# A change to a kernel

A Trainium2 kernel in Tile. Each change is traced through the code before it is run; then its result is given, and at the end why.

## The inputs

From the reference program:

~~~python
D_MODEL = 1024
BATCH = 1
SEQ = 512
DEPTH = 2
CTX_LEN = 256
GRID_W = 64
EPS = 1e-6
F_GROUPS = 4
F_GROUP_DIM = D_MODEL // 16
F_WIDTH = F_GROUPS * F_GROUP_DIM
M_HEADS = 4
M_HEAD_DIM = D_MODEL // 16
M_WIDTH = M_HEADS * M_HEAD_DIM
M_CONV_W = 3
M_CHUNK = 128
M_GATES = 2 * 2 * M_HEADS
A_HEADS = 8
A_NOPE = D_MODEL // 16
A_ROPE = D_MODEL // 32
A_V = D_MODEL // 16
A_WIDTH = A_HEADS * A_V
Q_LORA = 3 * D_MODEL // 8
KV_LORA = D_MODEL // 4
ROPE_BASE = 10000.0
Q_BLOCK = 128
D_MIX = F_WIDTH + M_WIDTH + A_WIDTH
IN_SIZES = (F_WIDTH, 2 * M_WIDTH, M_WIDTH, M_WIDTH, M_GATES, Q_LORA, KV_LORA, A_ROPE)
IN_COLS = sum(IN_SIZES)
N_EXPERTS = 16
EC_FACTOR = 2
EXPERT_FF = D_MODEL
kernel_name = "hybrid_fnet_mlstm_mla_ec_diffusion"
_drawn_inputs = setup_inputs
def setup_inputs(seed: int = 0) -> dict:
    key = jax.random.key(seed)
    ks = jax.random.split(key, 24)
    nrm = lambda k, shape, s: jax.random.normal(k, shape, jnp.float32) * s
    L, D = DEPTH, D_MODEL
    return {
        "x": nrm(ks[0], (BATCH, SEQ, D), 1.0),
        "c": nrm(ks[1], (BATCH, D), 1.0),
        "ctx": nrm(ks[2], (BATCH, CTX_LEN, D), 1.0),
        "c_ctx": nrm(ks[3], (D,), 1.0),
        "ada_w": nrm(ks[4], (L, D, 6 * D), 0.5 * D ** -0.5),
        "ada_b": nrm(ks[5], (L, 6 * D), 0.01),
        "norm1_g": 1.0 + nrm(ks[6], (L, D), 0.05),
        "norm2_g": 1.0 + nrm(ks[7], (L, D), 0.05),
        "w_in": nrm(ks[8], (L, D, IN_COLS), D ** -0.5),
        "m_conv_w": nrm(ks[9], (L, M_CONV_W, 2 * M_WIDTH), M_CONV_W ** -0.5),
        "m_conv_b": nrm(ks[10], (L, 2 * M_WIDTH), 0.01),
        "m_ib": nrm(ks[11], (L, 2, M_HEADS), 0.1),
        "m_fb": 3.0 + nrm(ks[12], (L, 2, M_HEADS), 0.5),
        "m_norm_g": 1.0 + nrm(ks[13], (L, M_WIDTH), 0.05),
        "a_qnorm_g": 1.0 + nrm(ks[14], (L, Q_LORA), 0.05),
        "a_wq_up": nrm(ks[15], (L, Q_LORA, A_HEADS * (A_NOPE + A_ROPE)), Q_LORA ** -0.5),
        "a_kvnorm_g": 1.0 + nrm(ks[16], (L, KV_LORA), 0.05),
        "a_wkv_up": nrm(ks[17], (L, KV_LORA, A_HEADS * (A_NOPE + A_V)), KV_LORA ** -0.5),
        "w_out": nrm(ks[18], (L, D_MIX, D), D_MIX ** -0.5),
        "router_w": nrm(ks[19], (L, D, N_EXPERTS), D ** -0.5),
        "e_w_gate": nrm(ks[20], (L, N_EXPERTS, D, EXPERT_FF), D ** -0.5),
        "e_w_up": nrm(ks[21], (L, N_EXPERTS, D, EXPERT_FF), D ** -0.5),
        "e_w_down": nrm(ks[22], (L, N_EXPERTS, EXPERT_FF, D), EXPERT_FF ** -0.5),
        "final_g": 1.0 + nrm(ks[23], (D,), 0.05),
    }
def setup_inputs(seed=0):
    import zlib
    import numpy as np
    out = dict(_drawn_inputs(seed))
    spreads = {}
    factors = {'ctx': 3.354,
     'ada_b': 5.25,
     'norm1_g': 4.107,
     'norm2_g': 3.535,
     'm_conv_b': 8.0,
     'm_ib': 8.0,
     'm_norm_g': 7.721,
     'a_qnorm_g': 8.0,
     'a_kvnorm_g': 8.0}
    for name, (base, spread) in spreads.items():
        noise = np.random.default_rng([zlib.crc32(name.encode()), seed]).standard_normal(out[name].shape)
        drawn = base * np.exp(spread * noise) if base else spread * noise
        out[name] = __import__('jax').numpy.asarray(drawn.astype(out[name].dtype))
    for name, factor in factors.items():
        out[name] = (out[name] * factor).astype(out[name].dtype)
    return out
~~~

## The kernel

This version passes the check below. Parts that the changes do not touch are left out, as marked.

~~~python
import math
from contextlib import ExitStack
import numpy as np
import concourse.bass as bass
import concourse.tile as tile
from concourse import mybir
F = mybir.dt.float32
R = mybir.dt.float32r
U32 = mybir.dt.uint32
AF = mybir.ActivationFunctionType
OP = mybir.AluOpType
AX = mybir.AxisListType
L = 2
D = 1024
TX = 512
TC = 256
T = TX + TC
NT = T // 128
KD = D // 128
# ... lines 20 to 22 left out
CAP = CAPX + CAPC
SEGS = ((0, TX), (TX, TC))
EPS = 1e-6
BIG = 1e30
V_ADAB, V_N1, V_N2, V_CW, V_CB, V_QN, V_KVN, V_MN = 0, 48, 56, 64, 76, 80, 83, 85
V_IB, V_FB, V_LAYER = 87, 88, 89
# ... lines 29 to 42 stand in the diff
    gf = [g0 + d * 8 + 4 + h for d in range(2) for h in range(4)]
# ... lines 44 to 56 stand in the diff
    rsw = [64 + (j + 16) % 32 for j in range(32)]
# ... lines 58 to 69 stand in the diff
    v = np.zeros((128, NV), np.float32)
    for l in range(L):
        b = l * V_LAYER
# ... lines 73 to 88 left out
def _constants():
# ... lines 90 to 97 left out
    cm = np.ones((40, T), f32)
    cm[:, ::128] = 0.0
    o["cmask"] = cm
# ... lines 101 to 107 stand in the diff
    sp = np.zeros((128, 4, 128), f32)
    for d in range(2):
        for p in range(2):
# ... lines 111 to 124 left out
    cs, sn = np.cos(ang).astype(f32).T, np.sin(ang).astype(f32).T
# ... lines 126 to 140 left out
            ch[q, k, 0, q] = c64 * f
            ch[q, k, 1, q] = -s64 * f
            ch[q, k, 2, q] = s64 * f
# ... lines 144 to 156 stand in the diff
        self.XT = sb.tile([128, KD, T], F, name="XT")
        self.vec = sb.tile([128, NV], F, name="vec")
        nc.sync.dma_start(self.vec, io["vec"])
        self.ident = sb.tile([128, 128], F, name="ident")
        nc.sync.dma_start(self.ident, io["ident"])
        self.sel = sb.tile([128, 728], F, name="sel")
        nc.sync.dma_start(self.sel, io["sel"])
        self.ones = sb.tile([128, 128], F, name="ones")
        nc.vector.memset(self.ones, 1.0)
        self.eps = sb.tile([128, 1], F, name="eps")
        nc.vector.memset(self.eps, EPS)
# ... lines 168 to 174 stand in the diff
        return self.ps.tile([128, 1024], F, name="big", tag="big", bufs=3)
    def small(self):
        return self.ps.tile([128, 512], F, name="sm", tag="sm", bufs=2)
# ... lines 178 to 180 left out
    def mm(self, out, a, b, start, stop):
        self.nc.tensor.matmul(out, a, b, start=start, stop=stop)
    def tr(self, out, in_):
        p = in_.shape[0]
        self.nc.tensor.transpose(out, in_, self.ident[:p, :p])
    def low(self, out, x, h, eng=None):
        (eng or self.nc.vector).tensor_tensor(out=out, in0=x, in1=h.bitcast(F), op=OP.subtract)
    def copy(self, out, x):
        self.nc.scalar.activation(out, x, AF.Copy)
    def vslice(self, l, off, n=1):
        b = l * V_LAYER + off
        return self.vec[:, b:b + n]
# ... lines 193 to 200 left out
        nc.scalar.activation(r, t, AF.Exp, scale=-0.5)
        self.newton(r, v, t)
    def slot(self, dt=F, name="s3"):
        return self.s3.tile([128, T], dt, name=name, tag="s3", bufs=self.nslot)
# ... lines 205 to 215 left out
        ps = self.big()
# ... lines 217 to 221 left out
        return r
    def halves(self, x, w, name="hl"):
        h, lo = self.slot(R, name + "H"), self.slot(R, name + "L")
# ... lines 225 to 241 stand in the diff
            f, e = i == 0, i == len(ks) - 1
            for a, n in segs:
                self.mm(ps[:, a:a + n], wh(k), hh(k, a, n), f, False)
                self.mm(ps[:, a:a + n], wh(k), hl(k, a, n), False, False)
            for a, n in segs:
                self.mm(ps[:, a:a + n], wl(k), hh(k, a, n), False, e)
    def load_streams(self, pool):
        nc, io = self.nc, self.io
        for t in range(NT):
            xin = pool.tile([128, D], F, name="xin", tag="xin", bufs=6)
            nc.sync.dma_start(xin, io["x"][t * 128:(t + 1) * 128, :] if t < 4 else io["ctx"][(t - 4) * 128:(t - 3) * 128, :])
            for g in range(2):
# ... lines 254 to 256 left out
                dst = self.XT[:, 4 * g:4 * g + 4, t * 128:(t + 1) * 128]
                src = ps.rearrange("p (a b) -> p a b", b=128)
                if g == 0:
# ... lines 260 to 293 stand in the diff
        g = self.vslice(l, V_N2 if which else V_N1, 8)
        t = pool.tile([128, KD, 2], F, name="gain", tag="gain", bufs=1)
        nc.vector.tensor_scalar(t, sc, 1.0, None, op0=OP.add)
        nc.vector.tensor_tensor(out=t, in0=t, in1=g.unsqueeze(2).to_broadcast([128, KD, 2]), op=OP.mult)
        return t
    def attention(self, l):
        nc, io, tc = self.nc, self.io, self.tc
        ctxout = l < L - 1
        segs = SEGS if ctxout else SEGS[:1]
        hi = T if ctxout else TX
        nt = NT if ctxout else 4
        w = slice(0, hi)
        full = slice(0, T)
# ... lines 307 to 322 stand in the diff
            nc.sync.dma_start(masks.rearrange("p a b -> p (a b)"), io["masks"])
            hH, hL = [], []
            r = self.rstd_rows([self.XT[:, k, :] for k in range(KD)], SEGS, D)
            g = self.gain(mp, l, 0)
            for k in range(KD):
# ... lines 328 to 330 left out
                for s, (a, n) in enumerate(SEGS):
                    sh = self.mod[l][:, k, s:s + 1]
                    nc.vector.scalar_tensor_tensor(t1[:, a:a + n], self.XT[:, k, a:a + n], g[:, k, s:s + 1], r[:, a:a + n], op0=OP.mult, op1=OP.mult)
# ... lines 334 to 341 stand in the diff
            ps = group(MT_MISC, SEGS)
            gi, gf = self.slot(name="gi"), self.slot(name="gf")
# ... lines 344 to 352 left out
            for m in range(4):
# ... lines 354 to 362 left out
                nc.vector.tensor_scalar(ex, ex, 1.0, None, op0=OP.add)
                nc.vector.reciprocal(ex, ex)
# ... lines 365 to 371 stand in the diff
                    for k in range(KD):
                        wh, wl = parts[k // 4]
                        c = slice(k % 4 * 256, k % 4 * 256 + 256)
                        self.mm(ps, hH[k][:, sl], wh[:, c], k == 0, False)
# ... lines 376 to 431 stand in the diff
                at = lambda x: (lambda k: x[:, (4 * i + k) * 128:(4 * i + k + 1) * 128])
                self.mm3(ps, (at(wh), at(wl)), (lambda k, a, n: y[4 * g + k][0][:, a:a + n], lambda k, a, n: y[4 * g + k][1][:, a:a + n]), segs, list(range(4)))
# ... lines 434 to 436 left out
    def mlstm_rows(self, l, mp, gi, gf):
        nc = self.nc
        rw = lambda n: self.slot(name=n)[0:40, :]
        gi, gf = gi[0:40, :], gf[0:40, :]
# ... lines 441 to 446 left out
        nc.scalar.activation(e, e, AF.Exp, scale=-1.0)
        nc.scalar.activation(e, e, AF.Ln, bias=1.0)
        nc.vector.scalar_tensor_tensor(gf, gf, 0.0, e, op0=OP.min, op1=OP.subtract)
        b = rw("b")
        nc.vector.tensor_tensor_scan(b, cmask, gf, 0.0, op0=OP.mult, op1=OP.add)
# ... lines 452 to 464 left out
        def put(dst, q, src, func, scale):
            o = dst[0][q:q + 8, :]
            nc.scalar.activation(o[:, TX:T], src[0:8, 0:TC], func, scale=scale)
# ... lines 468 to 473 stand in the diff
        nc.sync.dma_start(Md[4:8, :], Mt[36:40, :])
        put(G, 0, gi, AF.Copy, 1.0)
        last = ch(M)[:, :, 127:128].to_broadcast([40, NT, 128])
# ... lines 477 to 482 stand in the diff
        put(G, 32, d1, AF.Exp, -1.0)
# ... lines 484 to 489 stand in the diff
        ps = self.small()
        for i in range(4):
# ... lines 492 to 494 left out
        GT = [self.slot(name="GT").rearrange("p (t c) -> p t c", c=256) for _ in range(2)]
        for t in range(NT):
            ps = self.small()
            for d in range(2):
# ... lines 499 to 504 stand in the diff
        order = ((4, 5, 0, 1, 2, 3), (5, 4, 3, 2, 1, 0))
        col = lambda t, d, q: GT[t // 3][:, t % 3, d * 128 + q * 32 + 4 * d:d * 128 + q * 32 + 4 * d + 4]
        C = mp.tile([128, 2, NT, 2, 130], F, name="C")
        nc.gpsimd.memset(C.rearrange("p a b c d -> p (a b c d)"), 0.0)
        for j in range(NT - 1):
            for d in range(2):
                t = order[d][j]
                kw = mp.tile([128, 4, 64], F, name="kw", tag="kw", bufs=3)
                nc.gpsimd.tensor_tensor(out=kw, in0=kt[t // 3][:, t % 3], in1=col(t, d, 2).unsqueeze(2).to_broadcast([128, 4, 64]), op=OP.mult)
                ps = self.small()
                for p in range(2):
                    self.mm(ps[:, p * 130:(p + 1) * 130], kw[:, 2 * p:2 * p + 2, :], va[:, t, 2 * p:2 * p + 2, :], True, True)
                for p in range(2):
                    for h in range(2):
                        r, c = slice(64 * h, 64 * h + 64), slice(65 * h, 65 * h + 65)
# ... lines 520 to 525 stand in the diff
            sl = slice(t * 128, (t + 1) * 128)
            S = self.big()
# ... lines 528 to 531 left out
            for d in range(2):
                j = order[d].index(t)
                mb = mp.tile([128, 4, 128], F, name="mb", tag="mb", bufs=2)
# ... lines 535 to 538 left out
                E = mp.tile([128, 512], F, name="E", tag="E", bufs=2)
# ... lines 540 to 549 left out
                nm = mp.tile([128, 4, 65], F, name="nm", tag="nm", bufs=2)
# ... lines 551 to 557 left out
                if d == 0:
                    nc.vector.tensor_tensor(out=hs[t], in0=nm[:, :, 0:64], in1=db, op=OP.mult)
# ... lines 560 to 565 stand in the diff
            nc.scalar.activation(sq, hs[t], AF.Square)
            nc.vector.tensor_reduce(out=ss[:, 0, 4 * t:4 * t + 4], in_=sq, axis=AX.X, op=OP.add)
# ... lines 568 to 579 left out
    def fourier(self, l, mp, fH, fL, y, segs):
        nc, io = self.nc, self.io
        dH, dL = [], []
        for k in range(4):
            raw = self.slot(name="draw")
            nc.sync.dma_start(raw[:, 0:520], io["dft"][:, 520 * k:520 * (k + 1)])
            h, lo = self.halves(raw, slice(0, 520), "dft")
            dH.append(h[:, 0:520].rearrange("p (f t) -> p f t", f=2))
            dL.append(lo[:, 0:520].rearrange("p (f t) -> p f t", f=2))
        raw = self.slot(name="craw")
        nc.sync.dma_start(raw, io["ch"])
        cH, cL = (x.rearrange("p (s b c) -> p s b c", s=2, b=3) for x in self.halves(raw, slice(0, T), "ch"))
        y[0], y[1] = [(self.slot(R, "yaH"), self.slot(R, "yaL")) for _ in range(2)]
        for s, (a, n) in enumerate(segs):
            step, w = (1, 258) if s == 0 else (2, 130)
            t0, nk = a // 128, n // 128
            for c in range(2):
                pH, pL = (self.slot(R, x)[:, 0:516].rearrange("p (f t) -> p f t", f=2) for x in ("pH", "pL"))
                for f in range(2):
                    ps = self.small()[:, 0:w]
                    for k in range(nk):
                        t = t0 + k
                        uh, ul = (x[t // 3][:, t % 3, c * 128:(c + 1) * 128] for x in (fH, fL))
                        th, tl = (x[k][:, f, 0:w * step:step] for x in (dH, dL))
                        self.mm(ps, uh, th, k == 0, False)
                        self.mm(ps, uh, tl, False, False)
                        self.mm(ps, ul, th, False, k == nk - 1)
                    self.copy(pH[:, f, 0:w], ps)
                    self.low(pL[:, f, 0:w], ps, pH[:, f, 0:w])
                half = n // 2
                for v in range(2):
                    ps = self.small()[:, 0:w]
                    for i, (f, tb) in enumerate(((0, 0), (1, 1 + v))):
                        self.mm(ps, cH[:, s, tb, :], pH[:, f, 0:w], i == 0, False)
                        self.mm(ps, cH[:, s, tb, :], pL[:, f, 0:w], False, False)
                        self.mm(ps, cL[:, s, tb, :], pH[:, f, 0:w], False, i == 1)
                    if v == 0:
                        src, lo, hi = ps[:, 0:half + 1], a, a + half + 1
                    else:
                        src, lo, hi = ps[:, half - 1:0:-1], a + half + 1, a + n
# ... lines 620 to 625 stand in the diff
        full = slice(0, T)
        with tc.tile_pool(name=f"ma{l}", bufs=1, side="right") as wp:
            rope = wp.tile([128, 2, T], F, name="rope")
# ... lines 629 to 635 left out
            nc.vector.tensor_tensor(out=krr[64:128, :], in0=krr[64:128, :], in1=rope[64:128, 0, :], op=OP.mult)
            ps = self.big()
# ... lines 638 to 644 stand in the diff
                sl = slice(t * 128, (t + 1) * 128)
                for k in range(2):
# ... lines 647 to 649 left out
                    self.mm(ps, nkv[k][1][:, sl], wh[:, c], False, k == 1)
                for h in range(8):
# ... lines 652 to 721 stand in the diff
        w = slice(0, segs[-1][0] + segs[-1][1])
        nt = w.stop // 128
        ps = self.big()
        for i in range(2):
            for g in range(4):
                k = 4 * i + g
                for a, n in segs:
                    self.mm(ps[32 * g:32 * g + 32, a:a + n], self.wr[:, l, k, :], hx[k][:, a:a + n], i == 0, i == 1)
        lg = self.slot(name="lg")
        self.copy(lg[:, w], ps[:, w])
        ps = self.small()
        for t in range(nt):
            self.mm(ps[:, t * 16:(t + 1) * 16], lg[:, t * 128:(t + 1) * 128], self.sel[:, 8:24], True, True)
        lv = ps[:, 0:nt * 16].rearrange("p (t e) -> p t e", e=16)
        sm = mp.tile([128, 3, NT], F, name="sm")
# ... lines 737 to 761 left out
        ps = self.small()
# ... lines 763 to 778 left out
    def moe(self, l):
        nc, io, tc = self.nc, self.io, self.tc
        ctxout = l < L - 1
        segs = SEGS if ctxout else SEGS[:1]
        cap = CAP if ctxout else CAPX
        w = slice(0, T if ctxout else TX)
        nt = NT if ctxout else 4
# ... lines 786 to 792 stand in the diff
                self.s3, self.nslot = hp, 16
                r = self.rstd_rows([self.XT[:, k, :] for k in range(KD)], segs, D)
                g = self.gain(mp, l, 1)
                hx = []
# ... lines 797 to 817 left out
            def turn(src, name):
                ps = self.big()
                for k in range(KD):
                    self.tr(ps[:, k * 128:k * 128 + cap], src[0:cap, k * 128:(k + 1) * 128])
                pv = ps.rearrange("p (k c) -> p k c", c=128)[:, :, 0:cap]
                h = ep.tile([128, KD, CAP], R, name=name + "H", tag=name + "H", bufs=2)
                lo = ep.tile([128, KD, CAP], R, name=name + "L", tag=name + "L", bufs=2)
                self.copy(h[:, :, 0:cap], pv)
                self.low(lo[:, :, 0:cap], pv, h[:, :, 0:cap])
                return h, lo
            def product(wname, e, x):
# ... lines 829 to 835 stand in the diff
                        self.mm(ps[0:cap, c], xl[:, k, 0:cap], wh[:, c], False, False)
                        self.mm(ps[0:cap, c], xh[:, k, 0:cap], wl[:, c], False, z)
# ... lines 838 to 880 left out
    def finish(self):
        nc, tc = self.nc, self.tc
        with tc.tile_pool(name="fin", bufs=1) as fp:
# ... lines 884 to 911 left out
    io = {k: nc.dram_tensor(f"in_{k}", a.shape, F, kind="ExternalInput").ap() for k, a in arrays.items()}
# ... lines 913 to 918 left out
~~~

## The check

Each version is built for the chip and then run in the instruction-level simulator with its race detector on. The run must end, and the outputs must be finite and agree with the reference within bounds. A version can fail by a data race, a semaphore race, a deadlock, NaN or inf, wrong values, a read of memory that it has not written, or a refusal by the build. The simulator fills memory that was never written with NaN and refuses most reads of bytes that still belong to an earlier tile. Tile gives a tile its slot at its first write; tiles of one tag take their slots in the order in which the code first writes them, while other ready work may be reordered; a deadlock over slots is found when the kernel is built. The race detector takes semaphore waits and drains, with what follows from them, as order. Queue order serves between TensorE's matmuls and transposes, except in the row-tile case below; on another engine it does not order a compute instruction's write after an earlier compute instruction's read, whatever the distance. It also counts as data races, when nothing orders them, two engines on one PSUM bank and 32-partition quadrant, reads included; two matmuls from different row tiles of one tiling mode into one bank and quadrant; and two Pool instructions in which different Q7 cores both read or both write the same 16 partitions, the cores being counted from each operand's start partition. A wait on an engine's compute instruction covers its earlier compute instructions. Most reads of SBUF or PSUM bytes last written under another tensor's name are refused, padding included.

## Change 1, to the kernel above

~~~diff
--- before.py
+++ after.py
@@ -29,14 +29,14 @@
 V_FG = L * V_LAYER
 V_C = V_FG + 8
 NV = V_C + 16
-MT_MISC, MT_QK, MT_CKV, MT_CQ, MT_O = 0, 1, 5, 7, 10
+MT_MISC, MT_QK, MT_O, MT_CKV, MT_CQ = 0, 1, 5, 7, 9
 NMT = 12
 def _layout(a):
     g = {k: np.ascontiguousarray(np.asarray(v)) for k, v in a.items()}
     o = {}
     o["x"] = g["x"][0]
     o["ctx"] = g["ctx"][0]
-    o["ada"] = g["ada_w"]
+    o["ada"] = g["ada_w"].reshape(L, KD, 128, 24, 256).transpose(0, 3, 2, 1, 4).reshape(L, 24, 128, 2048)
     w = g["w_in"]
     f0, qk0, v0, o0, g0, cq0, ckv0, kr0 = 0, 256, 768, 1024, 1280, 1296, 1680, 1936
     gi = [g0 + d * 8 + h for d in range(2) for h in range(4)]
@@ -44,13 +44,13 @@
     kr = [kr0 + j for j in range(32)]
     krs = [kr0 + (j + 16) % 32 for j in range(32)]
     cols = gi + kr[:24] + gf + kr[:24] + kr + krs
-    cols += list(range(qk0, qk0 + 512)) + list(range(ckv0, ckv0 + 256))
-    cols += list(range(cq0, cq0 + 384)) + list(range(o0, o0 + 256))
-    wt = w[:, :, cols].reshape(L, KD, 128, NMT, 128)
-    o["win"] = wt.transpose(0, 3, 2, 1, 4).reshape(L, NMT, 128, 1024)
+    cols += list(range(qk0, qk0 + 512)) + list(range(o0, o0 + 256))
+    cols += list(range(ckv0, ckv0 + 256)) + list(range(cq0, cq0 + 384))
+    wt = w[:, :, cols].reshape(L, KD, 128, NMT // 2, 2, 128)
+    o["win"] = wt.transpose(0, 3, 2, 4, 1, 5).reshape(L, NMT // 2, 128, 2048)
     cols = list(range(f0, f0 + 256)) + list(range(v0, v0 + 256))
-    wt = w[:, :, cols].reshape(L, 2, 4, 128, 2, 256)
-    o["winfv"] = wt.transpose(0, 4, 1, 3, 2, 5).reshape(L, 4, 128, 1024)
+    wt = w[:, :, cols].reshape(L, KD, 128, 2, 256)
+    o["winfv"] = wt.transpose(0, 3, 2, 1, 4).reshape(L, 2, 128, 2048)
     wq = g["a_wq_up"].reshape(L, 3, 128, 8, 96)
     nope = list(range(64))
     rope = [64 + j for j in range(32)]
@@ -58,12 +58,14 @@
     ev = wq[:, :, :, 0::2][..., nope + rope + rsw]
     od = wq[:, :, :, 1::2][..., rope + rsw + nope]
     wq = np.stack([ev, od], 4)
-    o["wq"] = wq.transpose(0, 3, 2, 4, 1, 5).reshape(L, 4, 128, 768)
+    wq = wq.reshape(L, 3, 128, 2, 2, 2, 128)
+    o["wq"] = wq.transpose(0, 3, 2, 4, 5, 1, 6).reshape(L, 2, 128, 1536)
     wkv = g["a_wkv_up"].reshape(L, 2, 128, 8, 128)
-    o["wk"] = wkv[..., :64].reshape(L, 2, 128, 4, 128).transpose(0, 2, 3, 1, 4).reshape(L, 128, 1024)
-    o["wv"] = wkv[..., 64:].transpose(0, 2, 1, 3, 4).reshape(L, 128, 1024)
-    wo = g["w_out"].reshape(L, 2, 4, 128, 4, 2, 128)
-    o["wout"] = wo.transpose(0, 1, 4, 3, 5, 2, 6).reshape(L, 2, 4, 128, 1024)
+    wk = wkv[..., :64].reshape(L, 2, 128, 4, 128).transpose(0, 2, 3, 1, 4).reshape(L, 128, 1024)
+    wv = wkv[..., 64:].transpose(0, 2, 1, 3, 4).reshape(L, 128, 1024)
+    o["wkv"] = np.concatenate([wv, wk], 2)
+    wo = g["w_out"].reshape(L, 2, 4, 128, 2, 4, 128)
+    o["wout"] = wo.transpose(0, 1, 4, 3, 5, 2, 6).reshape(L, 2, 2, 128, 2048)
     wr = g["router_w"].reshape(L, KD, 128, NE).transpose(2, 0, 1, 3)
     o["wr"] = np.concatenate([wr, wr], 3).reshape(128, L * KD * 32)
     o["eg"], o["eu"], o["ed"] = g["e_w_gate"], g["e_w_up"], g["e_w_down"]
@@ -101,7 +103,7 @@
     sel = np.zeros((128, 8), f32)
     for i in range(4):
         for j in range(2):
-            sel[32 * i + j, 2 * i + j] = 1.0
+            sel[32 * i + j, j] = 1.0
     s16 = np.zeros((128, 16), f32)
     for i in range(4):
         s16[32 * i + np.arange(16), np.arange(16)] = 1.0
@@ -144,13 +146,22 @@
     o["ch"] = ch.reshape(128, 768).astype(f32)
     o["iota"] = np.broadcast_to(np.arange(512, dtype=f32), (128, 512))
     return {k: np.ascontiguousarray(a) for k, a in o.items()}
+def weave(a, b):
+    done = [False, False]
+    while not all(done):
+        for i, g in enumerate((a, b)):
+            if not done[i]:
+                try:
+                    next(g)
+                except StopIteration:
+                    done[i] = True
 class _Kernel:
     def __init__(self, es, tc, io, out, dbg=None):
         self.es, self.tc, self.nc, self.io, self.out = es, tc, tc.nc, io, out
         self.dbg = dbg or {}
         self.nl = 0
         nc = self.nc
-        sb = self.pool("sb", 1)
+        sb = self.sb = self.pool("sb", 1)
         self.ps = es.enter_context(tc.tile_pool(name="ps", bufs=2, space=bass.MemoryType.PSUM))
         self.dram = es.enter_context(tc.tile_pool(name="dram", bufs=1, space=bass.MemoryType.DRAM))
         nc.scalar.preload_act_table_set("natural_log_exp_and_others")
@@ -168,7 +179,8 @@
         self.wr = sb.tile([128, L, KD, 32], F, name="wr")
         self.iota = sb.tile([128, 512], F, name="iota")
         self.mod = [sb.tile([128, 48, 2], F, name=f"mod{l}") for l in range(L)]
-        self.cs = sb.tile([128, KD, 2], F, name="cs")
+        self.cs = sb.tile([128, KD, 32], F, name="cs")
+        self.fillers = []
     def pool(self, name, bufs, **kw):
         return self.es.enter_context(self.tc.tile_pool(name=name, bufs=bufs, **kw))
     def big(self):
@@ -225,17 +237,21 @@
         self.copy(h[:, w], x[:, w])
         self.low(lo[:, w], x[:, w], h[:, w])
         return h, lo
-    def piece(self, src, n=1024):
-        raw = self.ring.tile([128, 1024], F, name="raw", tag="raw", bufs=self.nraw)
+    def piece(self, src, n=2048):
+        raw = self.ring.tile([128, 2048], F, name="raw", tag="raw", bufs=self.nraw)
         self.nc.sync.dma_start(raw[:, :n], src)
         return raw
-    def split(self, raw, n=1024, pool=None):
-        pool = pool or self.ring
-        h = pool.tile([128, 1024], R, name="wH", tag="wH", bufs=self.nhl)
-        lo = pool.tile([128, 1024], R, name="wL", tag="wL", bufs=self.nhl)
-        self.copy(h[:, :n], raw[:, :n])
-        self.low(lo[:, :n], raw[:, :n], h[:, :n])
+    def split(self, raw, eng=None):
+        n = raw.shape[1]
+        h = self.ring.tile([128, 1024], R, name="wH", tag="wH", bufs=self.nhl)
+        lo = self.ring.tile([128, 1024], R, name="wL", tag="wL", bufs=self.nhl)
+        self.copy(h[:, :n], raw)
+        self.low(lo[:, :n], raw, h[:, :n], eng)
         return h, lo
+    def fill(self, n=1):
+        for _ in range(n):
+            if self.fillers:
+                self.fillers.pop(0)()
     def mm3(self, ps, w, h, segs, ks):
         (wh, wl), (hh, hl) = w, h
         for i, k in enumerate(ks):
@@ -260,34 +276,28 @@
                     nc.vector.tensor_copy(dst, src)
                 else:
                     self.copy(dst, src)
-        c = self.vec[:, V_C:V_C + 16]
-        cs = self.cs.rearrange("p a b -> p (a b)")
+        c = self.vec[:, V_C:V_C + 16].rearrange("p (k s) -> p k s", s=2)
+        nc.vector.memset(self.cs.rearrange("p a b -> p (a b)"), 0.0)
+        cs = self.cs[:, :, 0:2]
         nc.scalar.activation(cs, c, AF.Exp, scale=-1.0)
         nc.vector.tensor_scalar(cs, cs, 1.0, None, op0=OP.add)
         nc.vector.reciprocal(cs, cs)
         nc.vector.tensor_tensor(out=cs, in0=cs, in1=c, op=OP.mult)
-    def ada(self, l, third):
+    def ada(self, l, j):
         nc = self.nc
+        raw = self.piece(self.io["ada"][l, j])
         ps = self.small()
-        mrow = self.slot(name="mrow")[:, 0:512]
-        nc.gpsimd.memset(mrow, 0.0)
-        for k in range(KD):
-            for j in range(2):
-                c0 = 2048 * third + 1024 * j
-                raw = self.piece(self.io["ada"][l, k * 128:(k + 1) * 128, c0:c0 + 1024])
-                for q in range(2):
-                    g = 2 * j + q
-                    self.mm(ps[32 * g:32 * g + 2, :], self.cs[:, k, :], raw[:, q * 512:(q + 1) * 512], k == 0, k == KD - 1)
-        for g in range(4):
-            nc.vector.tensor_copy(mrow[32 * g:32 * g + 2, :], ps[32 * g:32 * g + 2, :])
+        for i in range(2):
+            for g in range(4):
+                k = 2 * g + i
+                self.mm(ps[32 * g:32 * g + 32, 0:256], self.cs[:, k, :], raw[:, k * 256:(k + 1) * 256], i == 0, i == 1)
+        row = self.sb.tile([128, 256], F, name="arow", tag="arow", bufs=2)
+        self.copy(row, ps[:, 0:256])
         pt = self.small()
-        for b in range(4):
-            self.mm(pt[:, b * 8:b * 8 + 8], mrow[:, b * 128:(b + 1) * 128], self.sel[:, 0:8], True, True)
-        dst = self.mod[l][:, 16 * third:16 * third + 16, :].rearrange("p (g b) s -> p g b s", b=4)
-        src = pt[:, 0:32].rearrange("p (b g s) -> p g b s", b=4, g=4)
-        bias = self.vslice(l, V_ADAB + 16 * third, 16).rearrange("p (g b) -> p g b", b=4)
-        for s in range(2):
-            nc.vector.tensor_tensor(out=dst[:, :, :, s], in0=src[:, :, :, s], in1=bias, op=OP.add)
+        for b in range(2):
+            self.mm(pt[:, b * 2:b * 2 + 2], row[:, b * 128:(b + 1) * 128], self.sel[:, 0:2], True, True)
+        bias = self.vslice(l, V_ADAB + 2 * j, 2).unsqueeze(2).to_broadcast([128, 2, 2])
+        nc.vector.tensor_tensor(out=self.mod[l][:, 2 * j:2 * j + 2, :], in0=pt[:, 0:4].rearrange("p (b s) -> p b s", s=2), in1=bias, op=OP.add)
     def gain(self, pool, l, which):
         nc = self.nc
         sc = self.mod[l][:, (1 + 3 * which) * 8:(2 + 3 * which) * 8, :]
@@ -307,16 +317,18 @@
         with ExitStack() as es:
             P = lambda name, bufs=1, **kw: es.enter_context(tc.tile_pool(name=f"{name}{l}", bufs=bufs, **kw))
             self.ring = P("ring")
-            self.nraw, self.nhl = 3, 3
+            self.nraw, self.nhl = 2, 3
             if l == 0:
                 with tc.tile_pool(name="xin", bufs=1) as xp:
                     self.load_streams(xp)
                 nc.sync.dma_start(self.wr.rearrange("p a b c -> p (a b c)"), io["wr"])
                 nc.sync.dma_start(self.iota, io["iota"])
             self.s3 = P("s3")
-            self.nslot = 34
+            self.nslot = 32
             if l == 0:
-                self.ada(0, 0)
+                for j in range(8):
+                    self.ada(0, j)
+                self.fillers = [(lambda a, b: lambda: self.ada(a, b))(a, b) for a in range(L) for b in range(24) if a or b >= 8]
             esr = ExitStack()
             mp = esr.enter_context(tc.tile_pool(name=f"mp{l}", bufs=1, side="right"))
             masks = mp.tile([128, 2, 128], F, name="masks")
@@ -334,8 +346,12 @@
                     nc.scalar.activation(hH[k][:, a:a + n], t1[:, a:a + n], AF.Identity, bias=sh)
                     nc.vector.scalar_tensor_tensor(hL[k][:, a:a + n], t1[:, a:a + n], sh, hH[k][:, a:a + n].bitcast(F), op0=OP.add, op1=OP.subtract)
             hh = (lambda k, a, n: hH[k][:, a:a + n], lambda k, a, n: hL[k][:, a:a + n])
+            win = {}
             def group(mt, sg):
-                wh, wl = self.split(self.piece(io["win"][l, mt]))
+                if mt % 2 == 0:
+                    win[0] = self.piece(io["win"][l, mt // 2])
+                wh, wl = self.split(win[0][:, 1024 * (mt % 2):1024 * (mt % 2) + 1024])
+                self.fill()
                 ps = self.big()
                 self.mm3(ps, (lambda k: wh[:, k * 128:(k + 1) * 128], lambda k: wl[:, k * 128:(k + 1) * 128]), hh, sg, list(range(KD)))
                 return ps
@@ -365,7 +381,8 @@
                 nc.vector.scalar_tensor_tensor(ex, cv, 0.125 if m >= 2 else 1.0, ex, op0=OP.mult, op1=OP.mult)
                 qk.append(ex)
             def tokmajor(j, nts, put):
-                parts = [self.split(self.piece(io["winfv"][l, 2 * j + i])) for i in range(2)]
+                raw = self.piece(io["winfv"][l, j])
+                parts = [self.split(raw[:, 1024 * i:1024 * i + 1024]) for i in range(2)]
                 for t in range(nts):
                     ps = self.small()[:, 0:256]
                     sl = slice(t * 128, (t + 1) * 128)
@@ -376,56 +393,61 @@
                         self.mm(ps, hH[k][:, sl], wl[:, c], False, False)
                         self.mm(ps, hL[k][:, sl], wh[:, c], False, k == KD - 1)
                     put(t, ps)
+                    yield
             va = mp.tile([128, NT, 4, 65], F, name="va")
             nc.gpsimd.memset(va, 1.0)
-            tokmajor(1, NT, lambda t, ps: self.copy(va[:, t, :, 0:64], ps.rearrange("p (a b) -> p a b", b=64)))
-            self.mlstm_rows(l, mp, gi, gf)
-            kt = [self.slot(name="kt").rearrange("p (t h d) -> p t h d", h=4, d=64) for _ in range(2)]
-            for t in range(NT):
-                ps = self.small()
-                for p in range(2):
-                    self.tr(ps[:, p * 128:(p + 1) * 128], qk[2 + p][:, t * 128:(t + 1) * 128])
-                self.copy(kt[t // 3][:, t % 3].rearrange("p a b -> p (a b)"), ps[:, 0:256])
-            so = []
-            for m in range(2):
-                ps = group(MT_O + m, segs)
-                o = self.slot(name="so")
-                nc.scalar.activation(o[:, w], ps[:, w], AF.Exp, scale=-1.0)
-                nc.vector.tensor_scalar(o[:, w], o[:, w], 1.0, None, op0=OP.add)
-                nc.vector.reciprocal(o[:, w], o[:, w])
-                so.append(o)
             y = [None] * 8
-            self.mlstm(l, mp, qk, kt, va, masks, so, y, nt, w)
+            def rest():
+                for m in range(2):
+                    ps = group(MT_O + m, segs)
+                    o = so[m]
+                    nc.scalar.activation(o[:, w], ps[:, w], AF.Exp, scale=-1.0)
+                    nc.vector.tensor_scalar(o[:, w], o[:, w], 1.0, None, op0=OP.add)
+                    nc.vector.reciprocal(o[:, w], o[:, w])
+                    yield
+                for m in range(2):
+                    ps = group(MT_CKV + m, SEGS)
+                    ckvT.append(self.slot(name="ckvT"))
+                    self.copy(ckvT[m], ps[:, 0:T])
+                    yield
+                for m in range(3):
+                    ps = group(MT_CQ + m, segs)
+                    cqT.append(self.slot(name="cqT"))
+                    self.copy(cqT[m][:, w], ps[:, w])
+                    yield
+                fH = [self.slot(R, "fH").rearrange("p (t c) -> p t c", c=256) for _ in range(2)]
+                fL = [self.slot(R, "fL").rearrange("p (t c) -> p t c", c=256) for _ in range(2)]
+                def putf(t, ps):
+                    self.copy(fH[t // 3][:, t % 3], ps)
+                    self.low(fL[t // 3][:, t % 3], ps, fH[t // 3][:, t % 3])
+                yield from tokmajor(0, nt, putf)
+                yield from self.fourier(l, mp, fH, fL, y, segs)
+            for _ in tokmajor(1, NT, lambda t, ps: self.copy(va[:, t, :, 0:64], ps.rearrange("p (a b) -> p a b", b=64))):
+                pass
+            so = [self.slot(name="so") for _ in range(2)]
             ckvT, cqT = [], []
-            for m in range(2):
-                ps = group(MT_CKV + m, SEGS)
-                ckvT.append(self.slot(name="ckvT"))
-                self.copy(ckvT[m], ps[:, 0:T])
-            for m in range(3):
-                ps = group(MT_CQ + m, segs)
-                cqT.append(self.slot(name="cqT"))
-                self.copy(cqT[m][:, w], ps[:, w])
-            fH = [self.slot(R, "fH").rearrange("p (t c) -> p t c", c=256) for _ in range(2)]
-            fL = [self.slot(R, "fL").rearrange("p (t c) -> p t c", c=256) for _ in range(2)]
-            def putf(t, ps):
-                self.copy(fH[t // 3][:, t % 3], ps)
-                self.low(fL[t // 3][:, t % 3], ps, fH[t // 3][:, t % 3])
-            tokmajor(0, nt, putf)
-            self.fourier(l, mp, fH, fL, y, segs)
-            if l == 0:
-                for th in (1, 2):
-                    self.ada(0, th)
+            def chain():
+                yield from self.mlstm_rows(l, mp, gi, gf)
+                kt = [self.slot(name="kt").rearrange("p (t h d) -> p t h d", h=4, d=64) for _ in range(2)]
+                for t in range(NT):
+                    ps = self.small()
+                    for p in range(2):
+                        self.tr(ps[:, p * 128:(p + 1) * 128], qk[2 + p][:, t * 128:(t + 1) * 128])
+                    self.copy(kt[t // 3][:, t % 3].rearrange("p a b -> p (a b)"), ps[:, 0:256])
+                yield
+                yield from self.mlstm(l, mp, qk, kt, va, masks, so, y, nt, w)
+            weave(chain(), rest())
             self.out_proj(l, 0, y, segs)
             esr.close()
             self.mla(l, cqT, ckvT, krr, y, segs, w, nt)
-            if l == 0:
-                for th in range(3):
-                    self.ada(1, th)
+            self.fill(48)
             self.out_proj(l, 1, y, segs)
     def out_proj(self, l, g, y, segs):
         nc = self.nc
         for j in range(4):
-            wh, wl = self.split(self.piece(self.io["wout"][l, g, j]))
+            if j % 2 == 0:
+                raw = self.piece(self.io["wout"][l, g, j // 2])
+            wh, wl = self.split(raw[:, j % 2 * 1024:j % 2 * 1024 + 1024])
             for i in range(2):
                 m = 2 * j + i
                 ps = self.big()
@@ -468,6 +490,7 @@
             nc.scalar.activation(o[:, 0:TX], src[0:8, TC:T], func, scale=scale)
             q2 = q if dst[1] is not dst[0] else 32
             nc.scalar.activation(dst[1][q2:q2 + 8, 0:T][:, ::-1], src[32:40, :], func, scale=scale)
+        yield
         put([Mt, Mt], 0, M, AF.Copy, 1.0)
         Md = self.dram.tile([8, T], F, name=f"Md{l}")
         nc.sync.dma_start(Md[0:4, :], Mt[0:4, :])
@@ -477,6 +500,7 @@
         m0 = m[:, 0:NT].unsqueeze(2).to_broadcast([40, NT, 128])
         d2 = rw("d2")
         nc.vector.tensor_tensor(out=ch(d2), in0=ch(gi), in1=last, op=OP.subtract)
+        yield
         put(G, 64, d2, AF.Exp, 1.0)
         d1 = rw("d1")
         nc.vector.tensor_tensor(out=ch(d1), in0=ch(M), in1=m0, op=OP.subtract)
@@ -484,6 +508,7 @@
         d3 = rw("d3")
         nc.vector.tensor_tensor(out=d3, in0=M, in1=b, op=OP.add)
         put(G, 96, d3, AF.Exp, -1.0)
+        yield
         ar = mp.tile([40, 8], F, name="ar")
         nc.vector.tensor_tensor(out=ar[:, 0:NT], in0=m[:, 0:NT], in1=ch(M)[:, :, 127], op=OP.subtract)
         nc.scalar.activation(ar[:, 0:NT], ar[:, 0:NT], AF.Exp)
@@ -499,6 +524,7 @@
                 self.tr(ps[:, d * 128:(d + 1) * 128], G[d][:, t * 128:(t + 1) * 128])
             nc.vector.tensor_copy(GT[t // 3][:, t % 3], ps[:, 0:256])
         self.ast, self.GT, self.Md = ast, GT, Md
+        yield
     def mlstm(self, l, mp, qk, kt, va, masks, so, y, nt, w):
         nc = self.nc
         ast, GT, Md = self.ast, self.GT, self.Md
@@ -520,6 +546,7 @@
                         nc.vector.scalar_tensor_tensor(
                             C[r, d, j + 1, p, c], C[r, d, j, p, c], ast[r, 2 * d + p, j:j + 1],
                             ps[r, p * 130 + 65 * h:p * 130 + 65 * h + 65], op0=OP.mult, op1=OP.add)
+            yield
         hs2 = [self.slot(name="hs").rearrange("p (t h d) -> p t h d", h=4, d=64) for _ in range(2)]
         hs = [hs2[t // 3][:, t % 3] for t in range(NT)]
         for t in range(nt):
@@ -560,6 +587,7 @@
                 else:
                     nc.vector.tensor_tensor(out=nm[:, :, 0:64], in0=nm[:, :, 0:64], in1=db, op=OP.mult)
                     nc.vector.tensor_tensor(out=hs[t], in0=hs[t], in1=nm[:, :, 0:64], op=OP.add)
+                yield
         ss = mp.tile([128, 3, NT * 4], F, name="ss")
         for t in range(nt):
             sq = mp.tile([128, 4, 64], F, name="sq", tag="kw", bufs=3)
@@ -620,6 +648,7 @@
                     yh, yl = y[c]
                     self.copy(yh[:, lo:hi], src)
                     self.low(yl[:, lo:hi], src, yh[:, lo:hi])
+                yield
     def mla(self, l, cqT, ckvT, krr, y, segs, w, nt):
         nc, io, tc = self.nc, self.io, self.tc
         scale = 96.0 ** -0.5
@@ -638,7 +667,8 @@
             for a, n in SEGS:
                 self.mm(ps[:, a:a + n], self.sel[64:128, 536:664], krr[64:128, a:a + n], True, True)
             kr = self.halves(ps, full, "kr")
-            wh, wl = self.split(self.piece(io["wv"][l]))
+            raw = self.piece(io["wkv"][l])
+            wh, wl = self.split(raw[:, 0:1024])
             vHL = [self.slot(R, "v").rearrange("p (t e) -> p t e", e=128) for _ in range(8)]
             for t in range(NT):
                 ps = self.small()
@@ -652,70 +682,98 @@
                     v = ps[:, h * 64:(h + 1) * 64]
                     self.copy(vHL[h][:, t, 0:64], v)
                     self.low(vHL[h][:, t, 64:128], v, vHL[h][:, t, 0:64])
-            raw = self.piece(io["wk"][l])
-            wkH = wp.tile([128, 4, 2, 128], R, name="wkH")
-            wkL = wp.tile([128, 4, 2, 128], R, name="wkL")
-            fl = lambda t: t.rearrange("p a b c -> p (a b c)")
-            self.copy(fl(wkH), raw)
-            self.low(fl(wkL), raw, fl(wkH))
-            for p in range(4):
+            wkH, wkL = (x.rearrange("p (a k c) -> p a k c", a=4, k=2) for x in self.split(raw[:, 1024:2048]))
+            ready, wq, yr, pts = {}, {}, {}, {}
+            def prep(hd):
+                p, h = hd // 2, hd % 2
+                if h == 0:
+                    ps = self.big()
+                    self.mm3(ps, (lambda k: wkH[:, p, k, :], lambda k: wkL[:, p, k, :]),
+                             (lambda k, a, n: nkv[k][0][:, a:a + n], lambda k, a, n: nkv[k][1][:, a:a + n]), SEGS, [0, 1])
+                    for i in range(2):
+                        kh, kl = self.slot(R, "kh"), self.slot(R, "kl")
+                        ready[hd + i] = [(kh, kl)]
+                        own, oth = (slice(0, 64), slice(64, 128)) if i == 0 else (slice(64, 128), slice(0, 64))
+                        self.copy(kh[own, :], ps[own, 0:T])
+                        self.low(kl[own, :], ps[own, 0:T], kh[own, :])
+                        nc.gpsimd.tensor_copy(kh[oth, :], kr[0][oth, :].bitcast(F))
+                        nc.gpsimd.tensor_copy(kl[oth, :], kr[1][oth, :].bitcast(F))
+                    if p % 2 == 0:
+                        wq[0] = self.piece(io["wq"][l, p // 2], 1536)
+                    wq[1] = self.split(wq[0][:, p % 2 * 768:p % 2 * 768 + 768])
+                    yr[p] = self.slot(name="yr")
+                qh, ql = wq[1]
                 ps = self.big()
-                self.mm3(ps, (lambda k: wkH[:, p, k, :], lambda k: wkL[:, p, k, :]),
-                         (lambda k, a, n: nkv[k][0][:, a:a + n], lambda k, a, n: nkv[k][1][:, a:a + n]), SEGS, [0, 1])
-                kk = []
-                for h in range(2):
-                    kh, kl = self.slot(R, "kh"), self.slot(R, "kl")
-                    kk.append((kh, kl))
-                    own, oth = (slice(0, 64), slice(64, 128)) if h == 0 else (slice(64, 128), slice(0, 64))
-                    self.copy(kh[own, :], ps[own, 0:T])
-                    self.low(kl[own, :], ps[own, 0:T], kh[own, :])
-                    self.copy(kh[oth, :], kr[0][oth, :].bitcast(F))
-                    self.copy(kl[oth, :], kr[1][oth, :].bitcast(F))
-                qh, ql = self.split(self.piece(io["wq"][l, p], 768), 768)
-                yr = self.slot(name="yr")
-                for h in range(2):
-                    ps = self.big()
-                    at = lambda x: (lambda k: x[:, (3 * h + k) * 128:(3 * h + k + 1) * 128])
-                    self.mm3(ps, (at(qh), at(ql)), (lambda k, a, n: nq[k][0][:, a:a + n], lambda k, a, n: nq[k][1][:, a:a + n]), segs, [0, 1, 2])
-                    qr = self.slot(name="qr")
-                    nc.vector.tensor_tensor(out=qr[:, w], in0=ps[:, w], in1=rope[:, h, w], op=OP.mult)
-                    q = self.halves(qr, w, "q")
-                    kh, kl = kk[h]
-                    for blk in range(nt // 2):
-                        k0 = 0 if blk < 2 else TX
-                        ksegs = SEGS if blk < 2 else SEGS[1:]
-                        kn = (T - k0) // 128
-                        pt = [wp.tile([128, 6, 256], R, name="pt", tag="pt", bufs=3) for _ in range(2)]
-                        for i in range(2):
-                            qs = slice((2 * blk + i) * 128, (2 * blk + i + 1) * 128)
-                            ps = self.big()
-                            for a, n in ksegs:
-                                self.mm(ps[:, a:a + n], q[0][:, qs], kh[:, a:a + n], True, False)
-                                self.mm(ps[:, a:a + n], q[0][:, qs], kl[:, a:a + n], False, False)
-                                self.mm(ps[:, a:a + n], q[1][:, qs], kh[:, a:a + n], False, True)
-                            st = wp.tile([128, 4], F, name="st", tag="st", bufs=4)
-                            nc.vector.tensor_reduce(out=st[:, 0:1], in_=ps[:, k0:T], axis=AX.X, op=OP.max)
-                            nc.vector.tensor_scalar(st[:, 1:2], st[:, 0:1], -scale, None, op0=OP.mult)
-                            pr = self.slot(name="pr")
-                            nc.scalar.activation(pr[:, k0:T], ps[:, k0:T], AF.Exp, scale=scale, bias=st[:, 1:2], accum_out=st[:, 2:3])
-                            nc.vector.reciprocal(st[:, 3:4], st[:, 2:3])
-                            nc.gpsimd.tensor_scalar(pr[:, k0:T], pr[:, k0:T], st[:, 3:4], 1.0, op0=OP.mult, op1=OP.mult)
-                            ps = self.big()
-                            for k in range(kn):
-                                self.tr(ps[:, k * 128:(k + 1) * 128], pr[:, k0 + k * 128:k0 + (k + 1) * 128])
-                            pv = ps[:, 0:kn * 128].rearrange("p (a b) -> p a b", b=128)
-                            o = slice(i * 128, (i + 1) * 128)
-                            self.copy(pt[0][:, 0:kn, o], pv)
-                            self.low(pt[1][:, 0:kn, o], pv, pt[0][:, 0:kn, o])
-                        ps = self.small()[:, 0:256]
-                        for k in range(kn):
-                            v = vHL[2 * p + h][:, k0 // 128 + k, :]
-                            self.mm(ps, v, pt[0][:, k, :], k == 0, False)
-                            self.mm(ps, v, pt[1][:, k, :], False, k == kn - 1)
-                        hv = wp.tile([64, 256], F, name="hv", tag="hv", bufs=2)
-                        self.copy(hv, ps[64:128, :])
-                        nc.vector.tensor_tensor(out=yr[64 * h:64 * h + 64, blk * 256:blk * 256 + 256], in0=ps[0:64, :], in1=hv, op=OP.add)
-                y[4 + p] = self.halves(yr, w, "yc")
+                at = lambda x: (lambda k: x[:, (3 * h + k) * 128:(3 * h + k + 1) * 128])
+                self.mm3(ps, (at(qh), at(ql)), (lambda k, a, n: nq[k][0][:, a:a + n], lambda k, a, n: nq[k][1][:, a:a + n]), segs, [0, 1, 2])
+                qr = self.slot(name="qr")
+                nc.vector.tensor_tensor(out=qr[:, w], in0=ps[:, w], in1=rope[:, h, w], op=OP.mult)
+                ready[hd].append(self.halves(qr, w, "q"))
+            def keys(blk):
+                return (0, SEGS) if blk < 2 else (TX, SEGS[1:])
+            def scores(hd, blk, i):
+                (kh, kl), q = ready[hd]
+                k0, ksegs = keys(blk)
+                qs = slice((2 * blk + i) * 128, (2 * blk + i + 1) * 128)
+                ps = self.big()
+                for a, n in ksegs:
+                    self.mm(ps[:, a:a + n], q[0][:, qs], kh[:, a:a + n], True, False)
+                    self.mm(ps[:, a:a + n], q[0][:, qs], kl[:, a:a + n], False, False)
+                    self.mm(ps[:, a:a + n], q[1][:, qs], kh[:, a:a + n], False, True)
+                st = wp.tile([128, 4], F, name="st", tag="st", bufs=8)
+                nc.vector.tensor_reduce(out=st[:, 0:1], in_=ps[:, k0:T], axis=AX.X, op=OP.max)
+                nc.vector.tensor_scalar(st[:, 1:2], st[:, 0:1], -scale, None, op0=OP.mult)
+                pr = self.slot(name="pr")
+                nc.scalar.activation(pr[:, k0:T], ps[:, k0:T], AF.Exp, scale=scale, bias=st[:, 1:2], accum_out=st[:, 2:3])
+                nc.vector.reciprocal(st[:, 3:4], st[:, 2:3])
+                nc.gpsimd.tensor_scalar(pr[:, k0:T], pr[:, k0:T], st[:, 3:4], 1.0, op0=OP.mult, op1=OP.mult)
+                return pr
+            def turn(hd, blk, i, pr):
+                k0, _ = keys(blk)
+                kn = (T - k0) // 128
+                if i == 0:
+                    pts[hd, blk] = [wp.tile([128, 6, 256], R, name="pt", tag="pt", bufs=4) for _ in range(2)]
+                pt = pts[hd, blk]
+                ps = self.big()
+                for k in range(kn):
+                    self.tr(ps[:, k * 128:(k + 1) * 128], pr[:, k0 + k * 128:k0 + (k + 1) * 128])
+                pv = ps[:, 0:kn * 128].rearrange("p (a b) -> p a b", b=128)
+                o = slice(i * 128, (i + 1) * 128)
+                self.copy(pt[0][:, 0:kn, o], pv)
+                self.low(pt[1][:, 0:kn, o], pv, pt[0][:, 0:kn, o])
+            def values(hd, blk):
+                k0, _ = keys(blk)
+                kn = (T - k0) // 128
+                p, h = hd // 2, hd % 2
+                pt = pts.pop((hd, blk))
+                ps = self.small()[:, 0:256]
+                for k in range(kn):
+                    v = vHL[hd][:, k0 // 128 + k, :]
+                    self.mm(ps, v, pt[0][:, k, :], k == 0, False)
+                    self.mm(ps, v, pt[1][:, k, :], False, k == kn - 1)
+                hv = wp.tile([64, 256], F, name="hv", tag="hv", bufs=2)
+                self.copy(hv, ps[64:128, :])
+                nc.vector.tensor_tensor(out=yr[p][64 * h:64 * h + 64, blk * 256:blk * 256 + 256], in0=ps[0:64, :], in1=hv, op=OP.add)
+                if h == 1 and blk == nt // 2 - 1:
+                    y[4 + p] = self.halves(yr.pop(p), w, "yc")
+            units = [(hd, blk, i) for hd in range(8) for blk in range(nt // 2) for i in range(2)]
+            LAG = 3
+            probs = {}
+            prep(0)
+            for n in range(len(units) + LAG + 1):
+                if n < len(units):
+                    u = units[n]
+                    probs[n] = scores(*u)
+                    if u[1:] == (0, 1) and u[0] < 7:
+                        prep(u[0] + 1)
+                m = n - LAG
+                if 0 <= m < len(units):
+                    turn(*units[m], probs.pop(m))
+                m = n - LAG - 1
+                if 0 <= m < len(units) and units[m][2] == 1:
+                    values(*units[m][:2])
+                if n % 2:
+                    self.fill()
     def route(self, l, mp, segs, hx):
         nc = self.nc
         ctxout = len(segs) > 1
@@ -786,7 +844,7 @@
         with ExitStack() as es:
             P = lambda name, **kw: es.enter_context(tc.tile_pool(name=f"{name}{l}", bufs=1, **kw))
             self.ring = P("ering")
-            self.nraw, self.nhl = 8, 4
+            self.nraw, self.nhl = 5, 4
             mp = P("mo")
             hd = self.dram.tile([w.stop, D], F, name=f"hd{l}")
             with tc.tile_pool(name=f"hx{l}", bufs=1) as hp:
@@ -829,7 +887,10 @@
                 xh, xl = x
                 ps = self.big()
                 for k in range(KD):
-                    wh, wl = self.split(self.piece(io[wname][l, e, k * 128:(k + 1) * 128, :]))
+                    if k % 2 == 0:
+                        raw = self.ring.tile([128, 2048], F, name="raw", tag="raw", bufs=self.nraw)
+                        nc.sync.dma_start(raw.rearrange("p (k n) -> p k n", k=2), io[wname][l, e, k * 128:(k + 2) * 128, :].rearrange("(k p) n -> p k n", p=128))
+                    wh, wl = self.split(raw[:, k % 2 * 1024:k % 2 * 1024 + 1024], nc.gpsimd if k in (2, 5) else None)
                     f, z = k == 0, k == KD - 1
                     for c in (slice(0, 512), slice(512, 1024)):
                         self.mm(ps[0:cap, c], xh[:, k, 0:cap], wh[:, c], f, False)
~~~

### Trace

1. The hunks in order:
   - `_layout`: MT order, doubled pieces for `ada`, `win`, `winfv`, `wq`, `wkv`, `wout`.
   - `sel`: the ada selector becomes `sel[32*i+j, j]`.
   - `weave` is added; `self.sb`, `cs` [128,KD,32] and `fillers` are new.
   - `piece`/`split`: `raw` becomes [128,2048], and `split` takes a slice.
   - `ada(l, j)`: 24 pieces per layer, PSUM `sm`, new tag `arow`.
   - `attention`: `nraw` 3→2, `nslot` 34→32. Chain and rest become generators woven together, over tag `s3` and PSUM tags `sm` and `big`.
   - `out_proj`: one piece per two `j`.
   - yields in `mlstm_rows`, `mlstm` and `fourier`.
   - `mla`: software pipeline with lag 3, `pt` bufs 4, `wkH`/`wkL` moved to the ring.
   - `moe`: `nraw` 5, paired loads, some `low` calls on Pool.

2. Layout. MISC 0, QK 1–4, O 5–6, CKV 7–8, CQ 9–11 match `cols` (misc, qk, o, ckv, cq). For mt=5, `win[0]` is the piece loaded at mt=4 and the slice is 1024:2048; the host transpose puts the second tile of a pair there. For mt=11 the piece is number 5, the last. `wq` per pair is 2·3·128 = 768 columns, half of 1536. `wkv` has wv first, read as `raw[:, 0:1024]`. These agree.

3. `ada`. Row group g accumulates k=2g and 2g+1 into partitions 32g..32g+31, columns 0:256, with start at i=0 and stop at i=1. Each group sits in its own quadrant, and the Trainium skill's PSUM page gives zero regions per bank and quadrant, so the four groups do not clear one another. All 32 columns of `cs` are written: the memset covers it, then columns 0:2. The copy therefore reads 128 written partitions. The selector sums partitions 32g+j over g into output column j, completing the K sum. Values are right.

4. Ring `raw`, two buffers. Can the piece for mt=4, still wanted by mt=5, lock the ring? Between them come one filler piece and the `winfv` piece. The filler's slot returns after its matmuls, and slots come from a free pool, so `winfv` takes that one while the mt=4 piece stays. `winfv` is split whole at once, so its slot also returns. Closed by the early `parts = [self.split(...)...]`.

5. PSUM across yields. `tokmajor` yields after `put`, and `fourier` yields after its `v` loop. `mlstm` holds only `S = self.big()` over the d yield, while `group` takes one `big` of three. No `sm` tile is held by code order across a yield, unless its consumer is itself blocked; step 8 returns to that.

6. Tag `s3`, layer 0, 32 slots. Which tiles live long? `hH` and `hL` (8 each, full T width) are read by every `tokmajor(0)` step, up to t=5. Their allocation is in left-out lines. The old limit of 34 leaves room for them to be slots: 16 + `krr` + four `qk` + two each of `kt`, `so`, `GT`, `hs` is 29, and the four mLSTM output halves give 33, even counted as if all were live at once. `krr` lives until `mla`. The four `qk` are operands of the `mlstm` token loop. `so` serves its end, and `GT` its `col` reads. `ckvT` (2) and `cqT` (3) live until `mla`. Formerly `ckvT`, `cqT`, `fH` and `fL` came after `mlstm`, when `qk`, `GT`, `hs` and `so` were already free.

7. The weave order by hand. Chain steps: c1–c4 end at the four yields of `mlstm_rows`, c5 writes `kt`, c6–c10 are j=0..4, c11 is t=0, d=0. Rest steps: r1, r2 write `so`; r3, r4 `ckvT`; r5–r7 `cqT`; r8–r13 are `tokmajor(0)` t=0..5.
   - After r7: 16 + 1 (`krr`) + 4 (`qk`) + 2 (`GT`) + 2 (`kt`) + 2 (`so`) + 2 (`ckvT`) + 3 (`cqT`) = 32. All slots are taken.
   - r8 first writes `fH[0]` and `fL[0]`. These can only come from `kt`, freed when j=4 (c10) has used it. Order lists t=4,5,0,1,2 and 5,4,3,2,1, so both `kt` tiles are read through the last j.
   - c10 needs an `sm` tile for its `ps`. In code order t=0's `ps` (r8) and t=1's `ps` (r9) come before it. Both wait on `put`, which needs `fH[0]`, and `sm` has two buffers. That already closes a cycle: `fH[0]` ← `kt` ← j=4 ← `sm` ← `put(0)` ← `fH[0]`.

8. Does the lock survive if a hidden tile uses one slot fewer, say `krr` outside `s3`? Suppose `fH[0]` and `fL[0]` do get slots and `kt` is returned. At c11: 16 + 1 + 4 + 2 + 2 + 2 + 3 + 2 = 32, and `hs[0]`, first written by `nc.vector.tensor_tensor(out=hs[t], ...)`, is number 33. Without `krr` it fits as the 32nd, and r11's `fH[1]` is the 33rd.
   - What could be released? `qk`, `GT` and `so` wait for later token steps that write `hs`. `ckvT` and `cqT` wait for `mla`. `fH[0]`/`fL[0]` wait for `fourier`.
   - `hH`/`hL` wait for the t=5 matmuls of `tokmajor(0)`. Those need an `sm` tile after t=3 and t=4, whose `put` writes `fH[1]` and `fL[1]`, later in the tag than `hs[0]`.
   - So the holder chain returns on itself. Two slots must be miscounted before the lock opens: `fH[1]` and `fL[1]` would still bring the total to 35 with `hs[0]`.

9. Could reordering help? Tiles of one tag are first written in code order, so `fH[1]` cannot overtake `hs[0]`. No ready work outside the cycle gives back a slot: the fillers use `raw`, `sm` and `arow`, not `s3`.

10. `mla`, briefly. At `prep(2)` (n=7) the live tiles are about nkv 4, nq 6, kr 2, v 8, kh/kl of head 1, its q 2, four new keys, four `pr` and one `yr`, which is tight. `turn` returns `pr` without needing `s3`, and the matmuls release nkv only at the last pair. Nothing definite follows.

11. Other new accesses. Pool `tensor_copy` and `low` touch SBUF only: `kr` and `raw` lie in SBUF. The pairs keep the same start partition. `wkH` from the ring with nhl=3 is held while `wq` splits and filler pieces run; `ada` does not split, so three suffice. `moe` grows `raw` by 8 KiB per partition; its total cannot be formed from the printed lines.

12. Forecast. The deepest fault is the `s3` cycle of steps 7 and 8, found when slots are assigned at build, before any value is computed. It rests on `hH`, `hL` and `krr` being `s3` slots, which the 34 of the passing code allows. Deadlock is the expected first failure, with some doubt left by the hidden allocations.

Verdict before the run: it deadlocks (chance of passing: 14 in 100).

### Result

The version deadlocked.

~~~text
DeadlockException: Deadlock detected!
Tile raw_2816 (needed by I-2817, InstDMACopy from kernel.py::242) is waiting for a slot of tag 'raw' (without tag= or offset=, a tile's tag is its name) of pool 'ring0' (bufs=2); all of that tag's slots are held by raw_2504, raw_2622.
Tile wH_2564 (needed by I-2566, InstActivation from kernel.py::201) is waiting for a slot of tag 'wH' (without tag= or offset=, a tile's tag is its name) of pool 'ring0' (bufs=3); all of that tag's slots are held by wH_1705, wH_1709, wH_2506.
Tile hs_1830 (needed by I-1860, InstTensorTensor from kernel.py::586) is waiting for a slot of tag 's3' of pool 's30' (bufs=32); all of that tag's slots are held by GT_1299, GT_1300, ckvT_1287, ckvT_1397, cqT_1495, cqT_1589, cqT_1679, ex_592, ex_675, ex_756, ex_839, fH_1699, fL_1701, hH_361, hH_370, hH_379, hH_388, hH_397, hH_406, hH_415, hH_424, hL_362, hL_371, hL_380, hL_389, hL_398, hL_407, hL_416, hL_425, krr_514, so_1012, so_1013.
Tile sm_1969 (needed by I-1970, InstMatmult from kernel.py::194) is waiting for a slot of tag 'sm' (without tag= or offset=, a tile's tag is its name) of pool 'ps' (bufs=2); all of that tag's slots are held by sm_1861, sm_1913.
Tile nm_1961 (needed by I-1962, InstTensorTensor from kernel.py::578) is waiting for a slot of tag 'nm' (without tag= or offset=, a tile's tag is its name) of pool 'mp0' (bufs=2); all of that tag's slots are held by nm_1853, nm_1904.
Tile big_2193 (needed by I-2194, InstMatmult from kernel.py::194) is waiting for a slot of tag 'big' (without tag= or offset=, a tile's tag is its name) of pool 'ps' (bufs=3); all of that tag's slots are held by big_1954, big_2005, big_2119.
Tile E_2320 (needed by I-2321, InstActivation from kernel.py::567) is waiting for a slot of tag 'E' (without tag= or offset=, a tile's tag is its name) of pool 'mp0' (bufs=2); all of that tag's slots are held by E_2190, E_2258.
[cut]
~~~

## Trying a fix

Step 8 found it: `kt` went to `fH_1699` and `fL_1701`, so `hs_1830` is slot 33 of 32. `fourier` and `mla` overcommit `s3` too: defer the former, give `pr` its own tag. The Pool copies from partition 64 and `pr`'s scaling from partition 0 put different cores on partitions 64 to 127. The message is cut.

~~~diff
--- before.py
+++ after.py
@@ -416,4 +416,5 @@
                     self.copy(cqT[m][:, w], ps[:, w])
                     yield
+            def tail():
                 fH = [self.slot(R, "fH").rearrange("p (t c) -> p t c", c=256) for _ in range(2)]
                 fL = [self.slot(R, "fL").rearrange("p (t c) -> p t c", c=256) for _ in range(2)]
@@ -438,4 +439,6 @@
                 yield from self.mlstm(l, mp, qk, kt, va, masks, so, y, nt, w)
             weave(chain(), rest())
+            for _ in tail():
+                pass
             self.out_proj(l, 0, y, segs)
             esr.close()
@@ -697,6 +700,7 @@
                         self.copy(kh[own, :], ps[own, 0:T])
                         self.low(kl[own, :], ps[own, 0:T], kh[own, :])
-                        nc.gpsimd.tensor_copy(kh[oth, :], kr[0][oth, :].bitcast(F))
-                        nc.gpsimd.tensor_copy(kl[oth, :], kr[1][oth, :].bitcast(F))
+                        eng = nc.gpsimd if i else nc.vector
+                        eng.tensor_copy(kh[oth, :], kr[0][oth, :].bitcast(F))
+                        eng.tensor_copy(kl[oth, :], kr[1][oth, :].bitcast(F))
                     if p % 2 == 0:
                         wq[0] = self.piece(io["wq"][l, p // 2], 1536)
@@ -724,5 +728,5 @@
                 nc.vector.tensor_reduce(out=st[:, 0:1], in_=ps[:, k0:T], axis=AX.X, op=OP.max)
                 nc.vector.tensor_scalar(st[:, 1:2], st[:, 0:1], -scale, None, op0=OP.mult)
-                pr = self.slot(name="pr")
+                pr = wp.tile([128, T], F, name="pr", tag="pr", bufs=4)
                 nc.scalar.activation(pr[:, k0:T], ps[:, k0:T], AF.Exp, scale=scale, bias=st[:, 1:2], accum_out=st[:, 2:3])
                 nc.vector.reciprocal(st[:, 3:4], st[:, 2:3])
@@ -733,5 +737,5 @@
                 kn = (T - k0) // 128
                 if i == 0:
-                    pts[hd, blk] = [wp.tile([128, 6, 256], R, name="pt", tag="pt", bufs=4) for _ in range(2)]
+                    pts[hd, blk] = [wp.tile([128, 6, 256], R, name="pt", tag="pt", bufs=2) for _ in range(2)]
                 pt = pts[hd, blk]
                 ps = self.big()
@@ -767,10 +771,10 @@
                     if u[1:] == (0, 1) and u[0] < 7:
                         prep(u[0] + 1)
+                m = n - LAG - 1
+                if 0 <= m < len(units) and units[m][2] == 1:
+                    values(*units[m][:2])
                 m = n - LAG
                 if 0 <= m < len(units):
                     turn(*units[m], probs.pop(m))
-                m = n - LAG - 1
-                if 0 <= m < len(units) and units[m][2] == 1:
-                    values(*units[m][:2])
                 if n % 2:
                     self.fill()
~~~

`hs` now inherits both `kt` slots: exactly 32. `fourier` peaks near 30. In `mla`, `prep` of an even head needs exactly 32 without `pr`. Four `pr` tiles of 3072 bytes replace two `pt` tiles of 6144, so the pool keeps its size; `values` before `turn` makes two `pt` enough. Risks: slots in left-out lines, and the total space, notably the larger `moe` ring. Passing is somewhat likelier than not. Chance of passing: 60 in 100.

The patched version passed the check.

The deadlock is gone, which bears out the `hs` count; the patched version was not run on a chip. It cures the fault, giving up the weaving of `tokmajor(0)` and `fourier` into the mLSTM chain, and two `pt` buffers. No run tested the `mla` or Pool hunks alone; the `mla` counts rest partly on left-out lines. "exactly 32" holds for heads 2 and 4 of layer 0; head 0 needs about 27, and head 6 fewer than 32, since the matmuls release nkv at the last pair.

## Why change 1 failed

The deciding rule is the check's own: tiles of one tag are first written in code order, and a slot returns only after its tile's last use. A cycle of holders therefore cannot be passed by a later tile. Before the change, `self.mlstm(...)` stood before the first writes of `ckvT`, `cqT` and `fH` in the code, and the tag had 34 slots.

On a chip. The build stops while the instructions are being ordered, so no program exists and nothing reaches a chip.

The trace in hindsight. The forecast was right, and step 8 decided it with `hs[0]` as "number 33".

Step 7's count of 32 holds, but the cycle it closes is false. "both `kt` tiles are read through the last j": `kt[1]` (t=3 to 5) is last read at j=2. "← j=4 ← `sm`": the Pool multiply that reads `kt` writes a `kw` tile and needs no `sm` slot, so `kt` could be freed and `fH[0]`, `fL[0]` got slots.

Step 8: "Two slots must be miscounted" does not follow from its total, since 35 against 32 is three over. Once `hs[0]` has a slot, `GT[0]`, which `col` reads only for t=0 to 2, could give one back, so two may still be enough; the left-out lines of the token loop leave this open.

Step 10's list sums to 33, above 32, yet is called "tight". It also leaves out the new `qr` and its two halves, which make 36, or 32 without the four `pr`. The patched version moves `pr` out of the tag, so no run settles that count.

Step 11 checks the memory and start partitions of the Pool copies, but not their cores: a copy from partition 64 and `pr`'s scaling from partition 0 put different cores on partitions 64 to 127. No run showed a race there.

That `hH`, `hL` and `krr` are `s3` slots rested on left-out lines; the message confirms it.

To carry over. When a change reorders the first writes of a slot tag, as weaving two sequences does, or cuts the tag's slots, add up the live tiles at the first write of each new one, and follow which instruction, with its own slots, frees each holder.
